# A change to a kernel

A Trainium2 kernel in Tile. Each change is traced through the code before it is run; then its result is given, and at the end why.

## The inputs

From the reference program:

~~~python
D_MODEL = 2048
BATCH = 1
SEQ = 256
DEPTH = 1
DEC_BATCH = 8
DEC_SEQ = 8
PAST_LEN = 2048
PAGE_SIZE = 128
MIX_WIDTH = D_MODEL
RET_HEADS = 4
RET_DK = MIX_WIDTH // (4 * RET_HEADS)
RET_DV = 2 * RET_DK
RET_CHUNK = 128
NSA_HEADS = 8
NSA_KV_HEADS = 2
NSA_HD = MIX_WIDTH // (2 * NSA_HEADS)
NSA_GROUP = NSA_HEADS // NSA_KV_HEADS
CMP_BLOCK = 32
CMP_STRIDE = 16
CMP_HIDDEN = 2 * NSA_HD
SLC_BLOCK = 64
N_SELECT = 16
WINDOW = 512
NSA_QBLOCK = 32
N_BRANCH = 3
D_FF = ((8 * D_MODEL // 3 + 255) // 256) * 256
ROPE_THETA = 10000.0
LN_EPS = 1e-5
ALPHA = (2.0 * DEPTH) ** 0.25
BETA = (8.0 * DEPTH) ** -0.25
RET_Q = RET_HEADS * RET_DK
RET_V = RET_HEADS * RET_DV
NSA_Q = NSA_HEADS * NSA_HD
NSA_KV = NSA_KV_HEADS * NSA_HD
kernel_name = 'hymba_retnet_nsa_macaron_decoder'
F32 = jnp.float32
_first_inputs = setup_inputs
_narrow_inputs = setup_inputs
~~~

The reference program's inputs, by name, type and shape:

~~~text
x_prompt: float32 [1, 256, 2048]
x_sample: float32 [8, 8, 2048]
state_ret: float32 [1, 8, 4, 128, 256]
cache_nsa_kv: float32 [1, 160, 128, 4, 2, 128]
cache_win: float32 [1, 8, 512, 2, 2, 128]
page_table: int32 [8, 16]
ffn1_w_up: float32 [1, 2048, 11264]
ffn1_w_down: float32 [1, 5632, 2048]
ln1_g: float32 [1, 2048]
ln1_b: float32 [1, 2048]
w_in: float32 [1, 2048, 5656]
w_out: float32 [1, 2048, 2048]
ret_gn_g: float32 [1, 1024]
ret_gn_b: float32 [1, 1024]
cmp_pos_k: float32 [1, 32, 128]
cmp_w1_k: float32 [1, 32, 128, 256]
cmp_w2_k: float32 [1, 256, 128]
cmp_pos_v: float32 [1, 32, 128]
cmp_w1_v: float32 [1, 32, 128, 256]
cmp_w2_v: float32 [1, 256, 128]
ln2_g: float32 [1, 2048]
ln2_b: float32 [1, 2048]
ffn2_w_up: float32 [1, 2048, 11264]
ffn2_w_down: float32 [1, 5632, 2048]
ln3_g: float32 [1, 2048]
ln3_b: float32 [1, 2048]
~~~

## The kernel

This version passes the check below. Parts that the changes do not touch are left out, as marked.

~~~python
import math
import numpy as np
import concourse.bass as bass
import concourse.tile as tile
from concourse import mybir
F32 = mybir.dt.float32
F32R = mybir.dt.float32r
I32 = mybir.dt.int32
AF = mybir.ActivationFunctionType
ALU = mybir.AluOpType
AX = mybir.AxisListType
D = 2048
KT = 16
NT = 320
DFF = 5632
FT = 44
ALPHA = 2.0 ** 0.25
EPS = 1e-5
NEG = -1.0e30
SCALE = 128.0 ** -0.5
PAST = 2048
NTMP = 5
def pack_cols(w, groups):
    k = w.shape[0]
    out = []
    for g in groups:
        cols = np.concatenate([w[:, a:b] for a, b in g], axis=1)
        out.append(cols.reshape(k // 256, 2, 128, cols.shape[1]).transpose(0, 2, 1, 3))
    a = np.stack(out)
    return np.ascontiguousarray(a.reshape(-1, 128, 2 * a.shape[-1]))
def up_groups():
    return [[(s * 256, s * 256 + 256), (DFF + s * 256, DFF + s * 256 + 256)] for s in range(22)]
def vec_tiles(v):
    return v.reshape(-1, 128).T
# ... lines 35 to 42 left out
    m["vecs"] = c(np.concatenate([vec_tiles(v[0]) for v in (
        ln1_g, ln1_b, ln2_g, ln2_b, ln3_g, ln3_b, ret_gn_g, ret_gn_b)] + [state_decay()], axis=1))
# ... lines 45 to 72 left out
def log_gamma():
    return np.log1p(-np.exp2(np.float32(-5.0) - np.arange(4, dtype=np.float32)))
def state_decay():
    p, lg = np.arange(128)[:, None], log_gamma()[None, :]
    sds = np.where(p < 64, np.exp(lg * (7.0 - p % 8)), 0.0)
    return np.concatenate([np.exp(lg * (127.0 - p)), sds], axis=1).astype(np.float32)
def constants():
    f = np.float32
    pos = np.concatenate([np.arange(256), np.tile(PAST + np.arange(8), 8)]).astype(f)
    inv = (10000.0 ** (-np.arange(64) / 64.0)).astype(f)
    ang = inv[:, None] * pos[None, :]
    cos, sin = np.cos(ang).astype(f), np.sin(ang).astype(f)
    ct, st = np.concatenate([cos, cos]), np.concatenate([-sin, sin])
    p = np.arange(128)
    tri = np.where(p[None, :] <= p[:, None], 0.0, NEG)
    cm = np.full((128, 2, 2, 2, 16), NEG)
    for qt in range(2):
        for kv in range(2):
            for n in range(15):
                cm[:, qt, kv, kv, n] = np.where(16 * n + 31 <= 128 * qt + p, 0.0, NEG)
    cs = np.zeros((128, 128))
    cs[:, 127] = NEG
    i = p % 8
    bl = p // 64
    wm = np.where(np.arange(8)[None, :] > i[:, None], 0.0, NEG)
    t16 = np.arange(16)
    mn = np.where((t16[None, :] // 8 == bl[:, None]) & (t16[None, :] % 8 <= i[:, None]), 0.0, NEG)
    n = np.arange(127)[:, None]
    k = np.arange(32)[None, :]
    cover = np.zeros((128, 32))
    cover[:127] = np.clip(np.minimum(n * 16 + 32, (k + 1) * 64) - np.maximum(n * 16, k * 64), 0, None) / 32
    head = (p // 32 % 2) * 4 + p // 8 % 4
    hm = np.zeros((128, 8, 3))
    hm[p, head] = 1.0
    selt = np.zeros((128, 4, 128))
    for g in range(4):
        selt[(2 * g + bl) * 8 + i, g, p] = 1.0
    sum4 = np.tile(np.eye(32), (4, 1))
    idx30 = np.tile(np.arange(30.0), (128, 1))
    roff = (p[:, None] % 8) * 4 + np.arange(4)[None, :]
    c1 = [ct, st, tri, cm, cs, wm, mn, cover, hm, sum4, selt, idx30, roff]
    lg = log_gamma()
    dm = np.where(p[None, :] >= p[:, None], 1.0, 0.0)
    dmt = np.stack([dm * np.exp(lg[h] * np.maximum(p[None, :] - p[:, None], 0)) for h in range(4)], 1)
    dms = np.zeros((128, 4, 64))
    for b in range(8):
        for j in range(8):
            for q in range(j, 8):
                dms[b * 8 + j, :, b * 8 + q] = np.exp(lg * (q - j))
    dec = np.stack([np.concatenate([np.exp(lg[h] * (p + 1.0)), np.exp(lg[h] * (np.arange(8) + 1.0))]) for h in range(4)])
    dec = np.broadcast_to(dec[None], (128, 4, 136))
    own = (p[:, None] // 8 == np.arange(8)[None, :]).astype(f)
    selx = np.zeros((128, 2, 64))
    for ss in range(2):
        for j in range(4):
            for q in range(8):
                selx[32 * j + 8 * j + q, ss, (4 * ss + j) * 8 + q] = 1.0
    c2 = [dmt, dms, dec, own, selx]
    def cat(parts):
        return np.ascontiguousarray(np.concatenate([np.asarray(x).reshape(128, -1) for x in parts], axis=1).astype(f))
    return {"c1": cat(c1), "c2": cat(c2), "ident": np.eye(128, dtype=f)}
C1 = dict(ct=320, st=320, tri=128, cm=128, cs=128, wm=8, mn=16, cover=32, hm=24, sum4=32, selt=512, idx30=30, roff=4)
C2 = dict(dmt=512, dms=256, dec=544, own=8, selx=128)
LG = [math.log1p(-2.0 ** (-5.0 - h)) for h in range(4)]
class Builder:
    def __init__(self, nc, tc, I, O, sb, ps):
        self.nc, self.tc, self.I, self.O, self.sb, self.ps = nc, tc, I, O, sb, ps
        self.clock = 0.0
        self.kn_done = self.gates_done = self.pc_done = self.b_done = self.vn_done = False
        self.mixed = self.rv_all = self.win_done = self.slc_done = self.ln2_begun = False
        self.aside = self.rows_split = self.compressed = False
        self.a_count = self.b_groups = self.in_flight = self.posts = self.x_done = self.x_normal = self.x_came = 0
        self.bg = []
        self.free, self.held = ["x0", "x1", "x2", "x3"], {}
        self.n = 0
    def t(self, shape, tag, dt=F32, bufs=1):
        self.n += 1
        return self.sb.tile(shape, dt, name=f"{tag}_{self.n}", tag=tag, bufs=bufs)
    def p(self, tag, bufs=1):
        self.n += 1
        return self.ps.tile([128, 512], F32, name=f"{tag}_{self.n}", tag=tag, bufs=bufs)
    def x_room(self, k, shape, dt=F32):
        self.n += 1
        return self.x_rings[k].tile(shape, dt, name=f"x{k}_{self.n}")
    def hold(self):
        while not self.free:
            yield lambda: bool(self.free)
        tag = self.free.pop(0)
        ps = self.p(tag)
        self.held[id(ps)] = tag, ps
        return ps
    def drop(self, ps):
        self.free.append(self.held.pop(id(ps))[0])
    def mm(self, out, lhsT, rhs, start, stop, us):
        self.nc.tensor.matmul(out, lhsT, rhs, start=start, stop=stop)
        self.clock += us
    def mm3(self, out, wh, wl, xh, xl, start, stop, us=0.136):
        mm = self.nc.tensor.matmul
        mm(out, wh, xh, start=start, stop=False)
        mm(out, wh, xl, start=False, stop=False)
        mm(out, wl, xh, start=False, stop=stop)
        self.clock += 3 * us
    def split(self, hi, lo, src):
        self.nc.scalar.activation(hi, src, AF.Copy)
        self.nc.vector.tensor_tensor(lo, src, hi.bitcast(F32), op=ALU.subtract)
    def spawn(self, gen, delay=0.0):
        self.bg.append([self.clock + delay, gen, None])
    def ready(self):
        return [a for a in self.bg if a[2] is None or a[2]()]
    def tick(self, limit=2):
        for task in self.ready():
            if task[0] <= self.clock and limit:
                self.step(task)
                limit -= 1
    def step(self, task):
        self.bg.remove(task)
        try:
            d = next(task[1])
        except StopIteration:
            return
        task[2] = d if callable(d) else None
        task[0] = self.clock + (0.0 if callable(d) else d)
        self.bg.append(task)
    def until(self, cond):
        while not cond():
            task = min(self.ready(), key=lambda a: a[0])
            self.clock = max(self.clock, task[0])
            self.step(task)
    def drain(self):
        self.until(lambda: not self.bg)
    def main(self, gen):
        for _ in gen:
            self.tick()
    def wstream(self, aps):
        self.wq, self.n_dma, self.n_split, self.n_used = aps, 0, 0, 0
        self.w_limit, self.ahead = 0, 2
        self.raws, self.halves = {}, {}
        self.raw = self.t([128, 4, 1024], "raw")
    def w_load(self):
        r = self.raw[:, self.n_dma % 4]
        self.nc.sync.dma_start(out=r, in_=self.wq[self.n_dma])
        self.raws[self.n_dma] = r
        self.n_dma += 1
    def w_feed(self):
        while True:
            if self.n_dma < min(self.w_limit, len(self.wq)) and self.n_dma - self.n_split < 4 \
                    and self.n_dma < self.n_used + self.ahead + 4:
                self.w_load()
            elif self.n_split < min(self.n_used + self.ahead, self.n_dma):
                self.w_split()
            else:
                break
    def w_split(self):
        i = self.n_split
        r = self.raws.pop(i)
        hi = self.t([128, 1024], f"wh{i % 3}", F32R)
        lo = self.t([128, 1024], f"wl{i % 3}", F32R)
        self.split(hi, lo, r)
        self.halves[i] = (hi, lo)
        self.n_split += 1
    def w_next(self):
        self.n_used += 1
        self.w_feed()
        assert self.n_used <= self.n_split, (self.n_used, self.n_split)
        return self.halves.pop(self.n_used - 1)
    def sweep(self, nkt, rhs, evac, pre=None, order=(0, 1, 2, 3)):
        acc = [None] * 4
        nch = nkt // 2
        for c in range(nch):
# ... lines 242 to 244 left out
            for j in range(4):
                if c == 0:
                    acc[j] = self.p(f"m{j}")
                for k in range(2):
                    kt = 2 * c + k
                    xh, xl = rhs(kt)
                    o = k * 512 + order[j] * 128
                    self.mm3(acc[j][:, :NT], wh[:, o:o + 128], wl[:, o:o + 128], xh, xl, kt == 0, kt == nkt - 1)
                if c == nch - 1:
                    evac(j, acc[j][:, :NT])
                yield
    def start(self):
        self.x_rings = [self.sb.ring(4 * KT * NT, name=f"x{k}") for k in range(2)]
        self.xh, self.xl = ([self.x_room(k, [128, NT], F32R) for _ in range(KT)] for k in range(2))
        raw = [self.t([128, 6, NT], f"G{5 + i}") for i in range(3)]
        self.xraw = [raw[q // 3][:, 2 * (q % 3):2 * (q % 3) + 2] for q in range(8)]
        for q in range(8):
            self.nc.sync.dma_start(out=self.xraw[q], in_=self.I["xT"][:, 2 * q:2 * q + 2, :])
            if q < 4:
                self.w_load()
        for q in range(2):
            self.x_split(q)
            self.w_split()
    def x_split(self, q):
        for kt in (2 * q, 2 * q + 1):
            self.split(self.xh[kt], self.xl[kt], self.xraw[q][:, kt % 2])
    def start_pre(self, c):
        if c < 6:
            self.x_split(c + 2)
        elif c == 7:
            self.constants()
    def x_rhs(self, kt):
        return self.xh[kt], self.xl[kt]
    def g_slot(self, f):
        return (f // 6, f % 6) if f < 36 else (6 + (f - 36) // 4, (f - 36) % 4)
    def window_copy(self, s):
        if 2 <= s < 10:
            self.nc.sync.dma_start(out=self.O["wold"][s - 2], in_=self.I["cwin"][s - 2, 8:512])
    def ffn_up(self, pre=None, hook=None):
        nc = self.nc
        self.g = [None] * 8
        for s in range(22):
# ... lines 287 to 289 left out
            def evac(j, ps):
                if j % 2 == 0:
                    st["a"] = self.t([128, NT], "t", bufs=NTMP)
                    nc.scalar.activation(st["a"], ps, AF.Silu)
                else:
                    i, r = self.g_slot(2 * s + j // 2)
                    if self.g[i] is None:
                        self.g[i] = self.t([128, 6 if i < 6 else 4, NT], f"G{i}")
                    nc.vector.tensor_tensor(self.g[i][:, r], st["a"], ps, op=ALU.mult)
            yield from self.sweep(KT, self.x_rhs, evac, pre if s == 0 else None, (0, 2, 1, 3))
    def ffn_down(self, coef, hook=None):
        rg = {}
        self.ln_begin(coef, ("x2", "x3"))
        def part(q):
            sw, c = divmod(q, 22)
            if sw > 3:
                return
            i, r = self.g_slot(2 * c)
            n = 6 if i < 6 else 4
            if r == 0:
                rg[sw, i] = (self.t([128, n, NT], f"r{i % 2}", F32R), self.t([128, n, NT], f"r{2 + i % 2}", F32R))
            hi, lo = rg[sw, i]
            self.split(hi[:, r:r + 2], lo[:, r:r + 2], self.g[i][:, r:r + 2])
        part(0)
        part(1)
        for sw in range(4):
            def rhs(kt):
                i, r = self.g_slot(kt)
                return rg[sw, i][0][:, r], rg[sw, i][1][:, r]
            def pre(c):
                part(22 * sw + c + 2)
                if sw == 0 and c == 4:
                    self.act_table(AF.Sqrt)
                if hook and sw == 3:
                    hook(c)
            yield from self.sweep(FT, rhs, lambda j, ps: self.ln_evac(sw, j, ps), pre)
    def ln_begin(self, coef, banks, spawn=True):
        ln = self.t([128, 3, NT], "ln")
        self.acc_d, self.acc_q, self.shift = ln[:, 0], ln[:, 1], ln[:, 2]
        self.d = [None] * KT
        self.ln_last = []
        self.ln_n, self.ln_banks = 0, banks
        self.ln_first, self.ln_shifted = True, False
        if spawn:
            self.spawn(self.ln_residual(coef))
    def ln_residual(self, coef):
        nc = self.nc
        for m in range(KT):
            t1 = self.t([128, NT], "t", bufs=NTMP)
            nc.scalar.activation(t1, self.xl[m].bitcast(F32), AF.Copy, scale=coef)
            d = self.x_room(1, [128, NT])
            nc.vector.scalar_tensor_tensor(d, self.xh[m].bitcast(F32), coef, t1, op0=ALU.mult, op1=ALU.add)
            self.d[m] = d
            yield 0.8
    def ln_accumulate(self, m):
        nc = self.nc
        sq = self.t([128, NT], "t", bufs=NTMP)
        nc.scalar.activation(sq, self.d[m], AF.Square)
        if m >= 12:
            self.ln_last.append((self.d[m], sq))
        elif self.ln_first:
            self.ln_first = False
            nc.gpsimd.tensor_copy(self.acc_d, self.d[m])
            nc.gpsimd.tensor_copy(self.acc_q, sq)
# ... lines 354 to 356 left out
    def put_aside(self, m):
        if self.aside:
            self.nc.sync.dma_start(out=self.x_aside[:, m], in_=self.d[m])
# ... lines 360 to 378 left out
    def ln_shift(self):
        nc = self.nc
        s = self.t([128, NT], "t", bufs=NTMP)
        nc.gpsimd.tensor_tensor(s, self.d[0], self.d[1], op=ALU.add)
        nc.gpsimd.tensor_tensor(s, s, self.d[2], op=ALU.add)
        nc.gpsimd.tensor_tensor(s, s, self.d[3], op=ALU.add)
        yield 4.0
        pc = yield from self.hold()
        self.mm(pc[:, :NT], self.ones, s, True, True, 0.54)
        nc.scalar.activation(self.shift, pc[:, :NT], AF.Copy, scale=0.5)
        self.drop(pc)
        yield 1.0
        for m in list(range(4, KT)) + list(range(4)):
            nc.vector.tensor_tensor(self.d[m], self.d[m], self.shift, op=ALU.subtract)
            if m == KT - 1:
                self.ln_shifted = True
            if m < 4:
                self.ln_accumulate(m)
                self.put_aside(m)
            yield 0.8
    def act_table(self, func):
        self.nc.scalar.activation(self.small()[:, 0:1], self.eps[:, 0:1], func)
    def ln_sum(self):
        i = self.ln_n
        for ps, src in zip(self.ln_sums, self.ln_last[i - 1] if i else (self.acc_d, self.acc_q)):
            self.mm(ps[:, :NT], self.ones, src, i == 0, i == 4, 0.54)
        self.ln_n += 1
    def ln_stats(self, eps, ahead=4):
        nc = self.nc
        p1, p2 = self.ln_sums
        while self.ln_n < 5:
            self.ln_sum()
        self.ln_last = []
        self.dl, self.rs = self.acc_d, self.acc_q
        self.free += self.ln_banks
        nc.scalar.activation(self.dl, p1[:, :NT], AF.Copy, scale=0.125)
        sq = self.t([128, NT], "t", bufs=NTMP)
        nc.scalar.activation(sq, p1[:, :NT], AF.Square, scale=0.125)
        var = self.t([128, NT], "t", bufs=NTMP)
        nc.vector.scalar_tensor_tensor(var, p2[:, :NT], 0.125, sq, op0=ALU.mult, op1=ALU.subtract)
        std = self.t([128, NT], "t", bufs=NTMP)
        nc.scalar.activation(std, var, AF.Sqrt, bias=self.eps[:, eps:eps + 1])
        for m in range(ahead):
            d = self.d[m]
            (nc.gpsimd if m else nc.vector).tensor_tensor(d, d, self.dl, op=ALU.subtract)
        self.ln_ahead = ahead
        nc.vector.reciprocal(self.rs, std)
    def ln_scale(self, m, shared=True):
        nc, d = self.nc, self.d[m]
        if m >= self.ln_ahead:
            (nc.gpsimd if shared and m % 3 == 9 else nc.vector).tensor_tensor(d, d, self.dl, op=ALU.subtract)
        (nc.gpsimd if shared and m % 3 else nc.vector).tensor_tensor(d, d, self.rs, op=ALU.mult)
    def ln_affine(self, m, col, y):
        self.nc.scalar.activation(y, self.d[m], AF.Identity, bias=self.vecs[:, col + KT + m:col + KT + m + 1],
                                  scale=self.vecs[:, col + m:col + m + 1])
    def ln_tiles(self, col):
        y = {}
        for step in range(KT + 2):
            if step < KT:
                self.ln_scale(step)
            m = step - 1
            if 0 <= m < KT:
                y[m] = self.t([128, NT], "t", bufs=NTMP)
                self.ln_affine(m, col, y[m])
            m = step - 2
            if m >= 0:
                self.xl[m] = self.x_room(1, [128, NT], F32R)
                self.split(self.xh[m], self.xl[m], y.pop(m))
            yield 1.3
    def constants(self):
        nc = self.nc
        self.ones = self.t([128, 128], "ones")
        nc.vector.memset(self.ones, 1.0 / 256.0)
        self.eps = self.t([128, 2], "eps")
        nc.gpsimd.memset(self.eps[:, 0:1], EPS)
        nc.gpsimd.memset(self.eps[:, 1:2], 4.0 * EPS)
        self.vecs = self.t([128, 120], "vecs")
        nc.sync.dma_start(out=self.vecs, in_=self.I["vecs"])
        self.ident = self.t([128, 128], "ident")
        nc.sync.dma_start(out=self.ident, in_=self.I["ident"])
        self.pts = self.t([1, 128], "pts", I32)
        nc.sync.dma_start(out=self.pts, in_=self.I["ptab"])
        self.ptv = self.t([128, 8], "ptv", I32)
        nc.sync.dma_start(out=self.ptv, in_=self.I["ptabv"])
        self.cpos = self.t([128, 2, 32], "cpos")
        nc.sync.dma_start(out=self.cpos, in_=self.I["cpos"])
        self.cw2 = []
        for n in "kv":
            w = self.t([128, 2, 128], f"cw2{n}")
            nc.sync.dma_start(out=w, in_=self.I["cw2" + n])
            self.cw2.append(w)
        self.posc = self.t([128, 4], "posc")
    def table(self, name, names, tag):
        n = sum(names.values())
        tl = self.t([128, 2048], tag)
        self.nc.sync.dma_start(out=tl[:, :n], in_=self.I[name])
        o = 0
        for k, w in names.items():
            setattr(self, "k_" + k, tl[:, o:o + w])
            o += w
    def chunks(self, name):
        a = self.I[name]
        return [a[i] for i in range(a.shape[0])]
    def pages(self, outs, name, b, j):
        a = b * 16 + j
        _, at = self.nc.values_load_multi_w_load_instructions(
            self.pts[0:1, a:a + len(outs)], engines=(mybir.EngineType.SP,), min_val=0, max_val=159,
            skip_runtime_bounds_check_because="a page table holds pages of the pool")
        for out, v in zip(outs, at):
            self.nc.sync.dma_start(out=out, in_=self.I[name][bass.ds(v, 1)].rearrange("o p f -> (o p) f"))
    def value_rows(self):
        nc = self.nc
        f = self.t([128, NT], "t", bufs=NTMP)
        nc.vector.tensor_copy(f[:, 0:8], self.ptv)
        nc.vector.tensor_scalar(f[:, 8:16], f[:, 0:8], 32.0, None, op0=ALU.mult)
        self.vrow = self.t([128, 8, 4], "vrow", I32)
        for c in range(4):
            nc.vector.tensor_scalar(self.vrow[:, :, c], f[:, 8:16], self.k_roff[:, c:c + 1], None, op0=ALU.add)
            yield 0.5
    def positions(self):
# ... lines 499 to 501 left out
        for n in range(16):
            yield 9.0
            kind, i = divmod(n, 8)
            if n < 15:
                raw[n + 1] = self.cw_load((n + 1) // 8, (n + 1) % 8)
            r = raw.pop(n)
            for k in range(4):
                w, pos = r[:, 256 * k:256 * k + 256], 16 * (k % 2) + 2 * i + k // 2
                pos = self.cpos[:, kind, pos:pos + 1]
                if i == 0 and k == 0:
                    nc.vector.tensor_scalar(acc[:, kind], w, pos, None, op0=ALU.mult)
                else:
# ... lines 514 to 516 left out
        for j in range(4):
            self.mm(ps[:, 2 * j:2 * j + 2], acc[:, j // 2, 128 * (j % 2):128 * (j % 2) + 128], self.ones[:, 0:2], True, True, 0.1)
        nc.scalar.activation(self.posc, ps[:, 0:8:2], AF.Copy, scale=256.0)
        self.drop(ps)
    def cw_load(self, kind, i):
        r = self.chunk[:, 1024 * (i % 2):1024 * (i % 2) + 1024]
        self.nc.sync.dma_start(out=r, in_=self.I["cw1" + "kv"[kind]][i])
        return r
    def cw_split(self, i, r):
        if self.cw[i] is None:
            self.cw[i] = self.t([128, 2, 1024], f"G{i}", F32R)
        self.split(self.cw[i][:, 0], self.cw[i][:, 1], r)
    def cw_sum(self, out, r):
        a = r.rearrange("p (s h f) -> p s h f", s=2, h=2)
        self.nc.gpsimd.tensor_tensor(out.rearrange("p (s f) -> p s f", s=2), a[:, :, 0], a[:, :, 1], op=ALU.add)
    def sums_room(self, i):
        return self.sums[:, 512 * i:512 * i + 512] if i < 4 else self.work[:, 512 * (i % 2):512 * (i % 2) + 512]
    def cs_split(self, i, r):
        if i < 6 and self.cs[i] is None:
            t = self.t([128, 2, 512], ("wh0", "wl0", "wh1", "wl1", "wh2", "wl2")[i], F32R)
            self.cs[i] = (t[:, 0], t[:, 1])
        self.split(*self.cs[i], r)
    def cx_load(self, kb, first, last):
        odd, b = divmod(kb % 4, 2)
        for j in range(first, last, 4):
            outs = []
            for k in range(j, min(j + 4, last)):
                room = self.rooms[odd][b]
                room, k = (room[0], k) if len(room) == 1 else (room[k // 8], k % 8)
                outs.append(room[:, 256 * k:256 * k + 256])
            self.pages(outs, ("pkc", "pvc")[kb // 8], kb % 8, j)
    def cx_ring(self, n):
        return [self.rr[n % 3][:, 768 * k:768 * k + 768].rearrange("p (t c) -> p t c", t=3) for k in range(2)]
    def cx_split(self, n):
        pair, s = divmod(n, 16)
        hi, lo = self.cx_ring(n)
        both = self.t([128, NT], "t", bufs=NTMP)[:, 0:256]
        at, src = 0, []
        for room in self.rooms[pair % 2]:
# ... lines 556 to 561 left out
        for x, c in src:
            view = lambda t: t[:, 0:2, c].rearrange("p t (g c) -> p t g c", c=8)
            self.split(view(hi), view(lo), x)
        self.split(hi[:, 2], lo[:, 2], both)
    def compress(self):
        raw = {}
        for n in range(128):
# ... lines 569 to 574 left out
            p, k = divmod(n - 13, 16)
            if 0 <= p < 6 and k < 8:
                self.cx_load(2 * p + 4 + k // 4, 4 * (k % 4), 4 * (k % 4) + 4)
            if n == 2:
# ... lines 579 to 594 left out
            for t in range(3):
                for f in range(2):
# ... lines 597 to 599 left out
                    else:
                        o = s2 * 256 + 128 * f
                        wh, wl = (self.cs[i][k][:, o:o + 128] for k in range(2))
                    self.mm3(acc[t][:, 256 * f:256 * f + 256], wh, wl, hi[:, t], lo[:, t], s == 0 and f == 0,
                             s == 15 and f == 1, 0.11)
                yield
            i, step = divmod(n - 49, 3)
            if 0 <= i < 8 and step == 0:
                r = raw.pop(i)
                self.cw_sum(self.vsum, r)
                self.cw_split(i, r)
                if i < 6:
                    raw[i + 2] = self.cw_load(1, i + 2)
            elif 0 <= i < 8 and step == 1:
                self.cs_split(i, self.vsum)
            if s == 15:
# ... lines 616 to 628 left out
    def x_back(self, tiles, room=None):
        for m in tiles:
            d = self.x_room(0, [128, 2, NT]) if room is None else room
            self.nc.sync.dma_start(out=d, in_=self.x_aside[:, m:m + 2])
            self.d[m:m + 2] = d[:, 0], d[:, 1]
    def gelu(self, hs, u, wait=0.0):
        nc = self.nc
        nc.vector.tensor_scalar(u, u, 0.044715, 1.0, op0=ALU.mult, op1=ALU.add)
        nc.vector.tensor_tensor(u, u, hs, op=ALU.mult)
        yield wait
        nc.scalar.activation(u, u, AF.Tanh, scale=math.sqrt(2.0 / math.pi))
        yield wait
        nc.vector.scalar_tensor_tensor(u, u, 1.0, hs, op0=ALU.add, op1=ALU.mult)
    def cpost(self, pair, acc):
# ... lines 643 to 650 left out
        for f in range(2):
# ... lines 652 to 657 left out
            nc.vector.tensor_tensor(u[:, 0:256], p, u[:, 0:256], op=ALU.add)
            nc.vector.tensor_tensor(rows[:, 0], two(c), two(u[:, 0:256]), op=ALU.subtract)
            if pair == 7 and f:
                self.free += ["x2", "x3", "x1"]
            yield 1.5
            pc = self.posc[:, 2 * kind + f:2 * kind + f + 1]
            nc.scalar.activation(u, y, AF.Square, bias=pc)
            nc.scalar.activation(y, y, AF.Identity, bias=pc)
            yield 1.5
# ... lines 667 to 683 left out
        if pair == 7:
# ... lines 685 to 687 left out
            self.kc = self.kc.rearrange("p b (v n) -> p b v n", v=2)
    def rope(self, ps, dst, scale=None):
        nc = self.nc
        sw = self.t([128, NT], "t", bufs=NTMP)
        sc = 1.0 if scale is None else scale
        nc.scalar.activation(sw[0:64], ps[64:128], AF.Copy, scale=sc)
        nc.scalar.activation(sw[64:128], ps[0:64], AF.Copy, scale=sc)
        nc.vector.scalar_tensor_tensor(dst, ps, sc, self.k_ct, op0=ALU.mult, op1=ALU.mult)
        nc.gpsimd.tensor_tensor(sw, sw, self.k_st, op=ALU.mult)
        nc.gpsimd.tensor_tensor(dst, dst, sw, op=ALU.add)
# ... lines 698 to 717 left out
    def q_of(self, h):
        return self.Q[h // 4][:, 320 * (h % 4):320 * (h % 4) + 320]
    def kcp(self, v):
        return self.Q[v][:, 1280:1312]
    def ks(self, v):
        return self.Q[v][:, 1312:1632]
    def kw(self, v):
        return self.Q[v][:, 1632:1952]
    def kv_out(self, i, src):
        self.nc.gpsimd.dma_start(out=self.O["kvo"][i], in_=src)
    def w_in_nsa(self):
        nc = self.nc
        def evac_q(kv):
            def f(j, ps):
                self.rope(ps, self.q_of(4 * kv + j))
                if j == 3:
                    src = self.Q[kv][:, 0:1280].rearrange("p (h t) -> p h t", h=4)[:, :, 256:320]
                    for b in range(8):
                        nc.gpsimd.tensor_copy(self.qs[:, 2 * b + kv].rearrange("p (h i) -> p h i", h=4),
                                              src[:, :, 8 * b:8 * b + 8])
            return f
        def evac_cmp(j, ps):
            o = 640 * (j // 2)
            for n, at in ((slice(0, 256), o + 256 * (j % 2)), (slice(256, 320), o + 512 + 64 * (j % 2))):
                dst = self.kvt[:, at:at + n.stop - n.start]
                if n.start == 0 and j < 2:
                    tmp = self.t([128, NT], "t", bufs=NTMP)
                    self.rope(ps, tmp)
                if j < 2:
                    nc.gpsimd.tensor_copy(dst, tmp[:, n])
                else:
                    nc.scalar.activation(dst, ps[:, n], AF.Copy)
                nc.gpsimd.dma_start(out=self.O["kvo"][j][:, n], in_=dst)
        def evac_slc(j, ps):
            dst = self.ks(j) if j < 2 else self.vst[j - 2]
            if j < 2:
                self.rope(ps, dst)
            else:
                nc.scalar.activation(dst, ps, AF.Copy)
            self.kv_out(4 + j, dst)
            self.slc_done = j == 3
        def evac_win(j, ps):
            dst = self.kw(j) if j < 2 else self.vwt[:, j - 2]
            if j < 2:
                self.rope(ps, dst)
            else:
                nc.scalar.activation(dst, ps, AF.Copy)
            self.kv_out(8 + j, dst)
            self.win_done = j == 3
        def pre(c):
            self.until(lambda: self.x_done >= min(KT, 2 * c + 4))
            if c == 5:
                self.spawn(self.value_rows())
# ... lines 771 to 842 left out
        def load(n):
            raw = stage[:, n % 2]
            nc.sync.dma_start(out=raw, in_=self.I["cw1" + "kv"[n // 8]][n % 8])
            return raw
# ... lines 847 to 892 left out
    def small(self):
        return self.t([128, 8], "sc", bufs=16)
    def coltile(self, ps, c, lhs, rhs, start, stop, us):
        for j in range(4):
            self.mm(ps[32 * j:32 * j + 32, c], lhs(j), rhs(j // 2, j % 2), start, stop, us)
    def softmax(self, s, sc, gate, after=(0.0, 0.0)):
        nc = self.nc
        nc.vector.tensor_reduce(sc[:, 1:2], s, axis=AX.X, op=ALU.max, negate=True)
        yield after[0]
        nc.scalar.activation(s, s, AF.Exp, bias=sc[:, 1:2], accum_out=sc[:, 2:3])
        yield after[1]
        nc.vector.reciprocal(sc[:, 0:1], sc[:, 2:3])
        if gate is not None:
            nc.vector.tensor_tensor(sc[:, 0:1], sc[:, 0:1], gate, op=ALU.mult)
# ... lines 907 to 995 left out
        self.ring, self.kv_tags = ["r2", "r3"], []
        self.kv_time = 0.0
        def feed():
            while len(kvq) < len(self.ring) - 1 and order:
                g, i = order.pop(0)
                self.kv_time = max(self.kv_time, self.clock + 2.5) + (4.5 if 0 < i < 5 else 3.0)
                kvq.append((self.kv_load(g, i), self.kv_time))
        def arrival():
            return max(0.0, kvq[0][1] - self.clock)
        def take():
            self.kv_tags.pop(0)
            return kvq.pop(0)[0]
# ... lines 1008 to 1028 left out
            def new_rows(keys, dst):
                pn = yield from self.hold()
                self.coltile(pn, slice(0, 16), q, lambda b, v: keys(v)[:, gs], True, True, 0.07)
                add(dst, pn[:, 0:16], SCALE, self.k_mn, op0=ALU.mult, op1=ALU.add)
                self.drop(pn)
# ... lines 1034 to 1074 left out
            def values(c, vt):
                n, pt = 1 if c == 5 else 4, pts.pop(c)
                at = 128 * ((c + 3) // 4)
                for k in range(n):
                    rhs = (lambda b, v: self.vnew[:, v]) if c == 5 else (lambda b, v: vt[:, b, k, 128 * v:128 * v + 128])
                    self.coltile(po, slice(at, at + 128), lambda j: pt[:, 128 * k + 32 * j:128 * k + 32 * j + 32],
                                 rhs, c in (0, 1, 5) and k == 0, c in (0, 4, 5) and k == n - 1, 0.081)
# ... lines 1082 to 1125 left out
        def evac_q(j, ps):
            if j == 0:
                self.until(lambda: self.a_count == 4)
                self.R1 = self.t([128, 6, NT], "K0")
                self.rq = [self.R1[:, h] for h in range(4)]
            self.rope(ps, self.rq[j])
        def evac_k(j, ps):
            if j == 0:
                self.until(lambda: self.vn_done)
                self.rk = [self.R1[:, 4], self.R1[:, 5], self.misc[:, 0:320], self.misc[:, 320:640]]
            self.rope(ps, self.rk[j], kscale)
        def evac_v(half):
            def f(j, ps):
                if half == 0 and j == 0:
                    self.until(lambda: "r1" not in self.kv_tags and self.pc_done)
                    self.R2 = self.t([128, 2048], "G2")
                    self.rv2 = self.R2[:, 640:1664]
                    nc.gpsimd.memset(self.rv2[64:128], 0.0)
                    self.R3 = self.t([128, 2, 1024], "r1")
                t = self.t([128, NT], "t", bufs=NTMP)
                nc.scalar.activation(t, ps, AF.Copy)
                self.spawn(self.rv_natural(4 * half + j, t), 1.0)
            return f
        def evac_g(half):
            def f(j, ps):
                self.until(lambda: self.b_done if half else self.vn_done)
                nc.scalar.activation(self.gate_of(4 * half + j), ps, AF.Silu)
            return f
# ... lines 1154 to 1163 left out
        def pre(c):
            if c:
                next(residual)
                next(residual)
# ... lines 1168 to 1171 left out
    def gate_of(self, i):
        if i < 4:
            return (self.R2[:, 0:320], self.R2[:, 320:640], self.R2[:, 1664:1984], self.misc[:, 640:960])[i]
        return self.ptr[:, 320 * i - 1280:320 * i - 960]
    def rv_natural(self, e, t):
        nc = self.nc
        pt = yield from self.hold()
        for tt in range(3):
            n = 128 if tt < 2 else 64
            nc.tensor.transpose(pt[:n, 128 * tt:128 * tt + 128], t[:, 128 * tt:128 * tt + n], self.ident)
        self.clock += 0.33
        c = slice(128 * e, 128 * e + 128)
        nc.scalar.activation(self.R3[:, :, c], pt[:, 0:256].rearrange("p (t e) -> p t e", t=2), AF.Copy)
        nc.vector.tensor_copy(self.rv2[0:64, c], pt[0:64, 256:384])
        self.drop(pt)
# ... lines 1187 to 1199 left out
    def mixed_storage(self):
        ma = self.t([128, 6, NT], "r0", F32R)
        mb = self.t([128, 6, NT], "r2", F32R)
        mc = self.t([128, 4, NT], "r3", F32R)
        self.mh, self.ml = [None] * 16, [None] * 16
        for h in range(8):
            self.mh[8 + h] = ma[:, h] if h < 6 else mb[:, h - 6]
            self.ml[8 + h] = mb[:, 2 + h] if h < 4 else mc[:, h - 4]
            self.split(self.mh[8 + h], self.ml[8 + h], self.q_of(h))
    def prompt(self, tag):
        nc = self.nc
        add = nc.vector.scalar_tensor_tensor
# ... lines 1212 to 1219 left out
        while self.heads:
# ... lines 1221 to 1238 left out
            pv = pa.rearrange("p (u n) -> p u n", u=2)
            nc.scalar.activation(two[1][:, :, 0:128], pv[:, :, 0:128], AF.Copy, scale=SCALE)
            add(two[1][:, :, 128:256], pv[:, :, 128:256], SCALE, tri, op0=ALU.mult, op1=ALU.add)
            self.drop(pa)
# ... lines 1243 to 1248 left out
            for i, a in enumerate(parts):
                nc.scalar.activation(a, a, AF.Exp, bias=sc[:, i:i + 1], accum_out=sm[:, i:i + 1])
            yield 3.0
            nc.vector.tensor_scalar(sm[:, 0:6], sm[:, 0:6], 1.0e-30, None, op0=ALU.max)
# ... lines 1253 to 1277 left out
            for i, val in enumerate((self.vcp, self.vnat[:, 0, v], self.vnat[:, 0, 2 + v])):
                self.mm(pa[:, 0:256], val, pt[:, 256 * i:256 * i + 256], i == 0, False, 0.43)
            for i, val in enumerate((self.vnat[:, 1, v], self.vnat[:, 1, 2 + v])):
                self.mm(pa[:, 128:256], val, pt[:, 768 + 128 * i:896 + 128 * i], False, i == 1, 0.22)
            yield 0.5
            nc.scalar.activation(self.q_of(h)[:, 0:256], pa[:, 0:256], AF.Copy)
# ... lines 1284 to 1286 left out
    def k_natural(self):
# ... lines 1288 to 1290 left out
        for tt in range(3):
# ... lines 1292 to 1295 left out
            self.clock += 0.44
            dec = self.vecs[:, 112:116] if tt < 2 else self.vecs[:, 116:120]
            for h in range(4):
                nc.scalar.activation(self.kn[:n, tt, 128 * h:128 * h + 128], pt[:n, 128 * h:128 * h + 128], AF.Copy,
                                     scale=dec[:n, h:h + 1])
            self.drop(pt)
            yield 1.0
        self.kn_done = True
    def state_load(self, h, tag):
        tl = self.t([128, 8, 256], tag)
        self.nc.sync.dma_start(out=tl, in_=self.I["st"][h])
        return tl
    def retention(self, heads, slot):
# ... lines 1309 to 1311 left out
        at, qd = w[:, 0:320], w[:, 320:640]
# ... lines 1313 to 1320 left out
        for h in heads:
            sin = self.state_in.pop(h)
            q, k = self.rq[h], self.rk[h]
            px = yield from self.hold()
# ... lines 1325 to 1358 left out
            self.mm(pb[:, 0:256], self.kn[:, 1, hk], self.R3[:, 1, hs], True, True, 0.43)
            st = self.t([128, NT], "t", bufs=NTMP)
            nc.vector.scalar_tensor_tensor(st[:, 0:256], s1, math.exp(128.0 * LG[h]), pb[:, 0:256], op0=ALU.mult, op1=ALU.add)
            self.drop(pb)
# ... lines 1363 to 1366 left out
            for e in range(2):
# ... lines 1368 to 1370 left out
                self.mm(px[:, 0:128], self.R3[:, 0, c], at[:, 0:128], True, True, 0.22)
                self.mm(px[:, 128:256], self.R3[:, 1, c], at[:, 128:256], True, False, 0.22)
                self.mm(px[:, 128:256], s1[:, ce], qd[:, 128:256], False, True, 0.22)
                self.mm(px[:, 256:320], self.rv2[:, c], at[:, 256:320], True, False, 0.43)
                for ss in range(2):
                    self.mm(px[:, 256:320], xs[ss][:, ce], self.k_selx[:, 64 * ss:64 * ss + 64], False, ss == 1, 0.43)
                nc.scalar.activation(o[:, e], px[:, 0:NT], AF.Copy)
                self.drop(px)
                yield 0.8
            self.spawn(self.group_norm(h, o, slot))
    def group_norm(self, h, o, slot):
# ... lines 1382 to 1388 left out
        for e in range(2):
            nc.vector.tensor_tensor(o[:, e], o[:, e], pb[:, 0:NT], op=ALU.subtract)
        self.drop(pb)
        yield 0.8
# ... lines 1393 to 1397 left out
        yield 0.5
        nc.scalar.activation(std, pb[:, 0:NT], AF.Sqrt, bias=self.eps[:, 0:1])
        self.drop(pb)
        yield 0.5
# ... lines 1402 to 1404 left out
        yield 2.5
        for e in range(2):
            i = 2 * h + e
            nc.scalar.activation(o[:, e], o[:, e], AF.Identity, bias=self.vecs[:, 104 + i:105 + i], scale=self.vecs[:, 96 + i:97 + i])
        yield 0.5
        for e in range(2):
            i = 2 * h + e
            nc.gpsimd.tensor_tensor(o[:, e], o[:, e], self.gate_of(i), op=ALU.mult)
        for e in range(2):
            i = 2 * h + e
            yield 0.8
            yield lambda: self.d[8 + i] is not None
            self.mh[i], self.ml[i] = self.xh[i], self.xh[8 + i]
            self.split(self.mh[i], self.ml[i], o[:, e])
        self.norm_busy[slot] = False
        self.n_ret -= 1
    def states(self):
        nc = self.nc
        state = [self.state_load(h, ("G4", "K1", "K0", "r1")[h]) for h in range(4)]
        self.km = [self.t([128, 4, 512], f"G{i}") for i in range(2)]
        for b in range(8):
            self.nc.gpsimd.tensor_scalar(self.km[b // 4][:, b % 4], self.kn[:, 2], self.k_own[:, b:b + 1], None, op0=ALU.mult)
            yield 1.0
        for h in range(4):
            if h == 3:
                yield lambda: self.ln2_begun
            sin = state[h]
            for b in range(0, 8, 2):
                pb = yield from self.hold()
                for u in range(2):
                    self.mm(pb[:, 256 * u:256 * u + 256], self.km[b // 4][:, b % 4 + u, 128 * h:128 * h + 128],
                            self.rv2[:, 256 * h:256 * h + 256], True, True, 0.43)
                two = sin[:, b:b + 2].rearrange("p b e -> p (b e)")
                nc.vector.scalar_tensor_tensor(two, two, math.exp(8.0 * LG[h]), pb, op0=ALU.mult, op1=ALU.add)
                self.drop(pb)
                yield 1.5
            nc.sync.dma_start(out=self.O["rss"][h], in_=sin)
    def ln1_task(self):
        yield 3.0
        self.ln_stats(1, 0)
        self.act_table(AF.Tanh)
    def x_scale(self):
        self.spawn(self.x_parts(), 2.0)
        for step in range(KT + 2):
            if step == 10:
                yield lambda: self.posts == self.compressed
                self.x_back([12])
                self.x_came = True
            if step < KT:
                self.ln_scale(step)
            if step > 1:
                self.ln_affine(step - 2, 0, self.d[step - 2])
                self.x_normal = step - 1
            yield 1.0
    def x_parts(self):
        for m in range(KT):
            yield lambda: self.x_normal > m and self.x_came and (self.compressed if m > 11 else self.rows_split)
            self.xh[m], self.xl[m] = (self.x_room(k, [128, NT], F32R) for k in range(2))
            self.split(self.xh[m], self.xl[m], self.d[m])
            self.x_done = m + 1
            yield 0.5
    def down1_hook(self, c):
        splits = {2: 0, 5: 1, 8: 2, 11: 3, 14: 4, 17: 5, 18: 6, 20: 7}
        loads = {0: 0, 1: 1, 3: 2, 6: 3, 9: 4, 12: 5, 15: 6, 17: 7}
        if c in splits:
            i = splits[c]
            r = self.chunk[:, 1024 * (i % 2):1024 * (i % 2) + 1024]
            self.cw_split(i, r)
            if i < 6:
                self.cw_sum(self.sums_room(i), r)
        if c in loads:
            self.cw_load(0, loads[c])
        if c == 0:
            self.rooms = [[[self.x_room(0, [128, 4096])], [self.raw.rearrange("p k f -> p (k f)")]], None]
            self.work = self.x_room(0, [128, 1024])
        if 8 <= c < 16:
            self.cx_load(0, 2 * c - 16, 2 * c - 14)
        if 16 <= c < 20:
            self.cx_load(1, 4 * c - 64, 4 * c - 60)
        if c == 21:
            self.rr = [self.t([128, 2080], t, F32R) for t in ("r0", "r2")]
            self.cs = [None] * 8
            self.first_splits(0)
    def first_splits(self, i):
        self.cx_split(i)
        self.cs_split(i, self.sums_room(i))
    def rr_rest(self):
        self.first_splits(1)
        self.rr.append(self.t([128, 2080], "r1", F32R))
        d = self.t([128, 2080], "r3")
        self.rooms[1] = [[self.x_room(1, [128, 4096])], [d[:, 0:2048], self.sums]]
        last = self.x_room(1, [128, 512], F32R)
        self.vsum = self.x_room(1, [128, 512])
        tails = [t[:, 1536:2048] for t in self.rr]
        self.cs[6:8] = (tails[0], tails[1]), (tails[2], last)
        self.cx_load(3, 0, 8)
        self.cx_load(2, 0, 16)
    def all(self, upto=None):
        nc = self.nc
        names = ("wup1", "wdn1", "win_nsa", "win_gate", "win_ret", "wout", "wup2", "wdn2")
        lists = {n: self.chunks(n) for n in names}
        q = lists["wup1"] + lists["wdn1"] + lists["win_nsa"][:24] + lists["win_gate"] + lists["win_nsa"][24:]
        q = q + lists["win_ret"] + lists["wout"] + lists["wup2"] + lists["wdn2"]
        self.wstream(q)
        self.w_limit = 176 + 88
        self.start()
        self.main(self.ffn_up(self.start_pre, self.window_copy))
        self.cw = [None] * 8
        self.sums, self.chunk = (self.t([128, 2048], f"K{i}") for i in range(2))
        self.spawn(self.positions())
        self.aside = True
        self.x_aside = nc.dram_tensor("x_aside", (128, KT, NT), F32, kind="Internal").ap()
        self.c_aside = nc.dram_tensor("c_aside", (128, 2, 2048), F32, kind="Internal").ap()
        self.main(self.ffn_down(2 * ALPHA, self.down1_hook))
        self.aside = False
        self.spawn(self.ln1_task())
        self.main(self.compress())
        self.nsa_storage()
        self.table("c1", C1, "G5")
        self.main(self.w_in_nsa())
        self.main(self.w_in_ret())
        self.main(self.w_out())
        self.ln_stats(0)
        tiles = self.ln_tiles(32)
        for _ in range(4):
            next(tiles)
        self.ln2_begun = True
        self.drain()
        def pre(c):
            for _ in range(3):
                next(tiles, None)
        self.main(self.ffn_up(pre))
        self.main(self.ffn_down(2 * ALPHA))
        self.drain()
        self.ln_stats(1, 13)
        for step in range(KT + 1):
            if step < KT:
                self.ln_scale(step, False)
            if step:
                m = step - 1
                if m % 6 == 4:
                    nc.vector.tensor_scalar(self.d[m], self.d[m], self.vecs[:, 64 + m:65 + m], self.vecs[:, 80 + m:81 + m],
                                            op0=ALU.mult, op1=ALU.add)
                else:
                    self.ln_affine(m, 64, self.d[m])
                nc.sync.dma_start(out=self.O["y"][:, m], in_=self.d[m])
    def w_out(self):
        def evac(sw):
            def f(j, ps):
                m = 4 * sw + j
                self.nc.vector.tensor_tensor(self.d[m], self.d[m], ps, op=ALU.add)
            return f
        for sw in range(4):
            yield from self.sweep(8, lambda kt: (self.mh[8 + kt], self.ml[8 + kt]), evac(sw))
        self.until(lambda: self.n_ret == 0)
        self.spawn(self.states())
        for sw in range(4):
            yield from self.sweep(8, lambda kt: (self.mh[kt], self.ml[kt]), lambda j, ps: self.ln_evac(sw, j, ps))
def outputs():
    return {"y": (128, KT, NT), "rsp": (128, 4, 256), "rss": (4, 128, 8, 256), "kvo": (12, 128, NT), "wold": (8, 504, 512)}
def results(r):
    y = r["y"].transpose(2, 1, 0).reshape(NT, D)
    kv = r["kvo"].reshape(6, 2, 128, NT)
    pk = kv[:, :, :, :256].transpose(3, 0, 1, 2)
    sk = kv[:, :, :, 256:].reshape(6, 2, 128, 8, 8).transpose(3, 4, 0, 1, 2)
    c = np.ascontiguousarray
    win = np.concatenate([r["wold"].reshape(8, 504, 2, 2, 128), sk[:, :, 4:]], axis=1)
    return (c(y[None, :256]), c(y[256:].reshape(8, 8, D)),
            c(r["rsp"].transpose(1, 0, 2)[None, None]),
            c(r["rss"].transpose(2, 0, 1, 3)[None]),
            c(pk[None, None, :, :4]), c(sk[None, :, :, :4]),
            c(pk[None, None, :, 4:]), c(win[None]))
def build(nc, tc, I, O, upto=None):
    with tc.tile_pool(name="sb", bufs=1) as sb, \
            tc.tile_pool(name="ps", bufs=1, space=bass.MemoryType.PSUM) as ps, tc.manual_schedule():
        Builder(nc, tc, I, O, sb, ps).all(upto)
def kernel(**inputs):
    import concourse.bacc as bacc
    from concourse.bass_utils import run_bass_kernel_spmd
    arrays = host_inputs(**{k: np.asarray(v) for k, v in inputs.items()})
    nc = bacc.Bacc("TRN2", target_bir_lowering=False, num_devices=1)
    I = {k: nc.dram_tensor(k, a.shape, mybir.dt.from_np(a.dtype), kind="ExternalInput").ap() for k, a in arrays.items()}
    O = {k: nc.dram_tensor(k, s, F32, kind="ExternalOutput").ap() for k, s in outputs().items()}
    with tile.TileContext(nc) as tc:
        build(nc, tc, I, O)
    return results(run_bass_kernel_spmd(nc, [arrays], core_ids=[0]).results[0])
~~~

## The check

Each version is built for the chip and then run in the instruction-level simulator with its race detector on. The run must end, and the outputs must be finite and agree with the reference within bounds. A version can fail by a data race, a semaphore race, a deadlock, NaN or inf, wrong values, a read of memory that it has not written, or a refusal by the build. The simulator fills memory that was never written with NaN and refuses most reads of bytes that still belong to an earlier tile. Tile gives a tile its slot at its first write; tiles of one tag take their slots in the order in which the code first writes them, while other ready work may be reordered; a deadlock over slots is found when the kernel is built. The race detector takes semaphore waits and drains, with what follows from them, as order. Queue order serves between TensorE's matmuls and transposes, except in the row-tile case below; on another engine it does not order a compute instruction's write after an earlier compute instruction's read, whatever the distance. It also counts as data races, when nothing orders them, two engines on one PSUM bank and 32-partition quadrant, reads included; two matmuls from different row tiles of one tiling mode into one bank and quadrant; and two Pool instructions in which different Q7 cores both read or both write the same 16 partitions, the cores being counted from each operand's start partition. A wait on an engine's compute instruction covers its earlier compute instructions. Most reads of SBUF or PSUM bytes last written under another tensor's name are refused, padding included.

## Change 1, to the kernel above

~~~diff
--- before.py
+++ after.py
@@ -423,27 +423,29 @@
             (nc.gpsimd if m else nc.vector).tensor_tensor(d, d, self.dl, op=ALU.subtract)
         self.ln_ahead = ahead
         nc.vector.reciprocal(self.rs, std)
-    def ln_scale(self, m, shared=True):
-        nc, d = self.nc, self.d[m]
+    def ln_center(self, m, engine):
         if m >= self.ln_ahead:
-            (nc.gpsimd if shared and m % 3 == 9 else nc.vector).tensor_tensor(d, d, self.dl, op=ALU.subtract)
-        (nc.gpsimd if shared and m % 3 else nc.vector).tensor_tensor(d, d, self.rs, op=ALU.mult)
-    def ln_affine(self, m, col, y):
-        self.nc.scalar.activation(y, self.d[m], AF.Identity, bias=self.vecs[:, col + KT + m:col + KT + m + 1],
-                                  scale=self.vecs[:, col + m:col + m + 1])
+            engine.tensor_tensor(self.d[m], self.d[m], self.dl, op=ALU.subtract)
+    def ln_scale(self, m, col):
+        d = self.d[m]
+        self.nc.vector.scalar_tensor_tensor(d, d, self.vecs[:, col + m:col + m + 1], self.rs, op0=ALU.mult, op1=ALU.mult)
+    def ln_offset(self, m, col):
+        return self.vecs[:, col + KT + m:col + KT + m + 1]
+    def ln_split(self, m, col):
+        d, b = self.d[m], self.ln_offset(m, col)
+        self.nc.scalar.activation(self.xh[m], d, AF.Identity, bias=b)
+        self.nc.vector.scalar_tensor_tensor(self.xl[m], d, b, self.xh[m].bitcast(F32), op0=ALU.add, op1=ALU.subtract)
     def ln_tiles(self, col):
-        y = {}
         for step in range(KT + 2):
             if step < KT:
-                self.ln_scale(step)
+                self.ln_center(step, self.nc.gpsimd)
             m = step - 1
             if 0 <= m < KT:
-                y[m] = self.t([128, NT], "t", bufs=NTMP)
-                self.ln_affine(m, col, y[m])
+                self.ln_scale(m, col)
             m = step - 2
             if m >= 0:
                 self.xl[m] = self.x_room(1, [128, NT], F32R)
-                self.split(self.xh[m], self.xl[m], y.pop(m))
+                self.ln_split(m, col)
             yield 1.3
     def constants(self):
         nc = self.nc
@@ -1444,6 +1446,7 @@
         self.ln_stats(1, 0)
         self.act_table(AF.Tanh)
     def x_scale(self):
+        nc = self.nc
         self.spawn(self.x_parts(), 2.0)
         for step in range(KT + 2):
             if step == 10:
@@ -1451,16 +1454,16 @@
                 self.x_back([12])
                 self.x_came = True
             if step < KT:
-                self.ln_scale(step)
+                self.ln_center(step, nc.gpsimd if step % 3 else nc.vector)
             if step > 1:
-                self.ln_affine(step - 2, 0, self.d[step - 2])
+                self.ln_scale(step - 2, 0)
                 self.x_normal = step - 1
             yield 1.0
     def x_parts(self):
         for m in range(KT):
             yield lambda: self.x_normal > m and self.x_came and (self.compressed if m > 11 else self.rows_split)
             self.xh[m], self.xl[m] = (self.x_room(k, [128, NT], F32R) for k in range(2))
-            self.split(self.xh[m], self.xl[m], self.d[m])
+            self.ln_split(m, 0)
             self.x_done = m + 1
             yield 0.5
     def down1_hook(self, c):
@@ -1539,14 +1542,14 @@
         self.ln_stats(1, 13)
         for step in range(KT + 1):
             if step < KT:
-                self.ln_scale(step, False)
+                self.ln_center(step, nc.vector)
+                self.ln_scale(step, 64)
             if step:
                 m = step - 1
                 if m % 6 == 4:
-                    nc.vector.tensor_scalar(self.d[m], self.d[m], self.vecs[:, 64 + m:65 + m], self.vecs[:, 80 + m:81 + m],
-                                            op0=ALU.mult, op1=ALU.add)
+                    nc.vector.tensor_scalar(self.d[m], self.d[m], self.ln_offset(m, 64), None, op0=ALU.add)
                 else:
-                    self.ln_affine(m, 64, self.d[m])
+                    nc.scalar.activation(self.d[m], self.d[m], AF.Identity, bias=self.ln_offset(m, 64))
                 nc.sync.dma_start(out=self.O["y"][:, m], in_=self.d[m])
     def w_out(self):
         def evac(sw):
~~~

### Trace

1. The hunks in order.
   - `ln_scale` is replaced by `ln_center(m, engine)`, which subtracts `self.dl`, and `ln_scale(m, col)`, a Vector op for `(d*g)*rs` in place.
   - `ln_affine` is replaced by `ln_offset`, a `[128,1]` slice of `vecs`, and `ln_split`, where ACT writes `xh = d + b` and Vector writes `xl = (d + b) - xh`.
   - `ln_tiles` drops its `y[m]` tiles (tag "t"). It centers at `step`, scales at `step-1` and splits at `step-2`, reading `d[m]`. `xl[m]` still comes from `x_room(1, ...)`.
   - `x_scale` gains `nc`, centers on Pool or Vector, and scales two steps later.
   - `x_parts` calls `ln_split(m, 0)` in place of `split`.
   - The final loop calls `ln_center` and `ln_scale(step, 64)`, then adds only the offset before the output DMA.

2. Does the algebra hold? The old value was `((d-dl)*rs)*g + b`; the new one is `((d-dl)*g)*rs + b`. The layer-norm columns of `vecs` are 16 per vector: g1 0..15, b1 16..31, g2 32..47, b2 48..63, g3 64..79, b3 80..95. For `col=32, m=15`, the gain is column 47 and the offset is 32+16+15 = 63. For `col=64, m=4`, the offset is column 84, which the old `80 + m` also gave. The values agree up to rounding. The low half is computed from the rounded `xh` as before.

3. Are the operands legal? `scalar_tensor_tensor(d, d, g, self.rs, ...)` has two SBUF tensors and one `[128,1]` pointer scalar, all starting at partition 0. By the Trainium skill's VectorE page, the start-quadrant hazard needs inputs in different quadrants; here there are none. Pool gets only SBUF operands. F32R outputs of ACT and Vector already occur in `split`. The Identity bias is a pointer operand, as in the old affine. This closes.

4. Is centering done exactly once? With `ln_stats(1, 0)`, `ln_ahead` is 0, so trips 0, 8 and 15 of `x_scale` all center. With `ln_stats(0)`, tiles 0..3 are already centered and `m >= 4` are centered in `ln_tiles`. With `ln_stats(1, 13)`, only 13..15 remain. In every loop the scale is issued after the center, and the cross-engine Pool-to-Vector edge is a tracked dependency on `d[m]`. No double subtraction.

5. Does anyone need the offset in `d` after `x_scale`? In the printed code `x_parts` is the reader, and it now adds `b`. `x_normal = step - 1` is set after `ln_scale(step-2)`, so for step 2 it is 1 and `x_parts` may take m = 0, already scaled. The residual is rebuilt by `ln_residual` from `xh` and `xl`, which contain the offset. `x_back([12])` brings in the unnormalised pair 12, 13 at step 10, before centering at step 12. This closes for the printed readers.

6. Is the `x_parts` read of `d[m]` exposed to its own rings? The old `split(self.xh[m], self.xl[m], self.d[m])` read `d[m]` in the ACT write of `xh` and in the Vector write of `xl`. `ln_split` reads the same source at the same two places, with the same destinations. Its set of accesses differs only by `vecs`, written by DMA in `constants`. No new overlap arises here.

7. The same question for `ln_tiles`, where the source changed from a separate `y` tile to `d[m]`. Which bytes does `d[m]` hold? The ring is `self.sb.ring(4 * KT * NT)`, 4·16·320 = 20480 bytes per partition. A `[128, NT]` fp32 tile takes 1280 bytes, and 20480/1280 = 16. `ln_residual` makes `d = self.x_room(1, [128, NT])` for all 16 m, so sixteen live `d` tiles fill ring 1 entirely.

8. Could something have moved the ring between `d[15]` and `xl[0]`? Part of `w_in_ret` is left out. Yet any other allocation from ring 1 after the sixteenth `d` would displace `d[0]`, which is still needed by `w_out` and the normalisation. So the first `x_room(1, ...)` in `ln_tiles` wraps onto the bytes of `d[0]`, the second onto `d[1]`, and the sixteenth onto `d[15]`.

9. In the old code this was closed by `y[m]`: `ln_affine(m, col, y[m])` was the last access to `d[m]`, at step m+1. At step m+2 `xl[m]` was first written from `y.pop(m)` and `xh[m]`, neither in ring 1. With every accessor of `d[m]` earlier, its room was free to give.

10. In the new code, for m = 0 at step 2: `self.xl[0] = self.x_room(1, ...)` gets no bytes yet. `activation(self.xh[0], d, ...)` reads `d[0]` and writes ring 0, which is harmless. Then `scalar_tensor_tensor(self.xl[m], d, b, self.xh[m].bitcast(F32), ...)` is both the first write of `xl[0]` and a read of `d[0]`. Its output needs the slot of `d[0]`. That slot is released only after every accessor of `d[0]`, and the instruction itself is one of them. The instruction waits for a release that waits for it.

11. Could it count as an ordinary in-place op? `d[m]` and `xl[m]` are two tiles with different names, unlike `ln_scale`, which writes `d` through the same tile. The address ranges would be exactly equal, so element-by-element hardware would tolerate it. The allocation does not rest on that. How exactly a ring releases room is not printed. If it gave the bytes early, the read of `d[0]` could instead be refused as another tile's bytes, or be allowed.

12. Remaining places. `xh[m]` in `ln_tiles` is overwritten as before, after its use as `mh`/`ml` by the matmuls of `w_out`, a tracked dependency. Dropping `y` lowers demand on tag "t". The last loop writes `d[m]` in place and then issues its DMA; it takes no ring room.

13. Weighing: the arithmetic, operands and engine order close. The one finding is step 10, met on every schedule at the first split of the second layer norm. The likely form is a slot cycle found when the kernel is built. Less likely are a refused stale read, or a pass if the ring permits same-instruction reuse.

Verdict before the run: it deadlocks (chance of passing: 21 in 100).

### Result

The version deadlocked.

~~~text
DeadlockException: Deadlock detected!
Tile x1_1791_20051 (needed by I-20053, InstTensorScalarPtr from kernel.py::437) is waiting for a slot of tag 'x1_65_67' of pool 'sb' (bufs=1); live tiles on the bytes of that tag's free slots: x1_1544_18151.
If tiles on the same bytes must be live at the same time, give one of them other bytes, for example with offset= or a larger ring window.
  line 1591, in kernel: with tile.TileContext(nc) as tc:
~~~

## Trying a fix

Step 10 found this: I-20053, the `xl` write in `ln_split` (line 437), needs room for x1_1791_20051 in ring 1 (tag x1_65_67) while reading `d[0]`, live as x1_1544_18151. In `ln_tiles`, `d[m]`'s last access must precede `xl[m]`'s first write; scaling into `y[m]` supplies that.

~~~diff
--- before.py
+++ after.py
@@ -427,14 +427,17 @@
         if m >= self.ln_ahead:
             engine.tensor_tensor(self.d[m], self.d[m], self.dl, op=ALU.subtract)
-    def ln_scale(self, m, col):
+    def ln_scale(self, m, col, out=None):
         d = self.d[m]
-        self.nc.vector.scalar_tensor_tensor(d, d, self.vecs[:, col + m:col + m + 1], self.rs, op0=ALU.mult, op1=ALU.mult)
+        out = d if out is None else out
+        self.nc.vector.scalar_tensor_tensor(out, d, self.vecs[:, col + m:col + m + 1], self.rs, op0=ALU.mult, op1=ALU.mult)
     def ln_offset(self, m, col):
         return self.vecs[:, col + KT + m:col + KT + m + 1]
-    def ln_split(self, m, col):
-        d, b = self.d[m], self.ln_offset(m, col)
+    def ln_split(self, m, col, src=None):
+        d = self.d[m] if src is None else src
+        b = self.ln_offset(m, col)
         self.nc.scalar.activation(self.xh[m], d, AF.Identity, bias=b)
         self.nc.vector.scalar_tensor_tensor(self.xl[m], d, b, self.xh[m].bitcast(F32), op0=ALU.add, op1=ALU.subtract)
     def ln_tiles(self, col):
+        y = {}
         for step in range(KT + 2):
             if step < KT:
@@ -442,9 +445,10 @@
             m = step - 1
             if 0 <= m < KT:
-                self.ln_scale(m, col)
+                y[m] = self.t([128, NT], "t", bufs=NTMP)
+                self.ln_scale(m, col, y[m])
             m = step - 2
             if m >= 0:
                 self.xl[m] = self.x_room(1, [128, NT], F32R)
-                self.ln_split(m, col)
+                self.ln_split(m, col, y.pop(m))
             yield 1.3
     def constants(self):
~~~

In `ln_tiles` the scale into `y[m]` at step m+1 becomes the last reader of `d[m]`, so its ring room is free before `xl[m]` is written at step m+2. The `y` tiles are first written and last read at the same steps as in the passing kernel, at most two live of five slots. `x_parts` and the final loop keep the in-place form. The remaining risk is a later fault that the build stop concealed. Chance of passing: 88 in 100.

The patched version passed the check.

The run confirms the repair for the simulator (no chip run was made). It cures the fault, giving up the in-place scale and the saved "t" tile in `ln_tiles`; the fused gain and separate offset stay. Reading the live tile as `d[0]` guesses at ring use in the left-out lines. "`x_parts` and the final loop keep the in-place form" should name `x_scale`: `x_parts` writes `xh` and `xl`.

## Why change 1 failed

A tile takes its slot at its first write, by the check's text, and that write waits for the last use of every tile written earlier on its bytes. An instruction that first writes a tile in a room must therefore not also read the tile still living there. Before the change `y[m]` kept the two apart: `ln_affine` was the last access to `d[m]`, and `split` read only `y` and `xh`.

On a chip. The build stops while the instructions are being ordered, so no program exists and nothing reaches a chip.

The trace in hindsight. The trace's verdict was right, and by the real cause. Step 10 decided it, resting on step 7's count (16 × 1280 = 20480) and step 9's account of what `y[m]` had protected.

Step 5 is false where it says that at step 2 "`x_parts` may take m = 0". Its wait also needs `self.x_came`, which `x_scale` sets at its step 10, and `self.rows_split`. The conclusion there does not change.

Step 8's wrap onto `d[0]`, then `d[1]`, rested on an inference about ring order with part of `w_in_ret` left out; the message supports an overlap with a live ring tile, not the index. Step 11's doubt is settled for this case: the ring gave no room to an instruction that still read the tile there. The patched version passes with `x_parts` still reading `self.d[m]`, which bears out step 6.

To carry over. When a change alters what the first write of a tile reads, for instance by removing a staging tile, check whether that instruction now also reads the tile whose slot or ring bytes it must take. Such a first write waits for its own read, even where the two address ranges would match exactly.
